# A change to a kernel

A Trainium2 kernel in raw Bass for eight cores. Each change is traced through the code before it is run; then its result is given, and at the end why.

## The inputs

From the reference program:

~~~python
D_MODEL = 2048
BATCH = 1
SEQ = 512
DEPTH = 1
CHUNK = 64
MIX_WIDTH = D_MODEL
HG_HEADS = 8
HG_HEAD_DIM = 128
HG_WIDTH = HG_HEADS * HG_HEAD_DIM
ATT_HEADS = 8
ATT_HEAD_DIM = 128
ATT_WIDTH = ATT_HEADS * ATT_HEAD_DIM
LEFT_CHUNKS = 8
BAND = (LEFT_CHUNKS + 1) * CHUNK
REL_CLIP = 128
D_FF = 5632
CONV_WIDTH = 3
PLE_DIM = 256
EPS = 1e-6
IN_SPLITS = (HG_WIDTH, HG_WIDTH, HG_WIDTH, HG_WIDTH, ATT_WIDTH, ATT_WIDTH, ATT_WIDTH)
IN_COLS = sum(IN_SPLITS)
kernel_name = "hybrid_hgrn2_chunkattn_convffn_ple"
_drawn_inputs = setup_inputs
def setup_inputs(seed: int = 0) -> dict:
    key = jax.random.key(seed)
    ks = jax.random.split(key, 20)
    f32 = jnp.float32
    nrm = lambda k, shape, s: jax.random.normal(k, shape, f32) * s
    return {
        "x": nrm(ks[0], (BATCH, SEQ, D_MODEL), 1.0),
        "p": nrm(ks[1], (DEPTH, BATCH, SEQ, PLE_DIM), 1.0),
        "norm_mix": 1.0 + nrm(ks[2], (DEPTH, D_MODEL), 0.02),
        "w_in": nrm(ks[3], (DEPTH, D_MODEL, IN_COLS), D_MODEL ** -0.5),
        "lb_logits": nrm(ks[4], (DEPTH + 1, HG_WIDTH), 0.5),
        "hg_norm": 1.0 + nrm(ks[5], (DEPTH, HG_HEAD_DIM), 0.02),
        "rel_bias": nrm(ks[6], (DEPTH, ATT_HEADS, 2 * REL_CLIP + 1), 0.5),
        "w_out": nrm(ks[7], (DEPTH, MIX_WIDTH, D_MODEL), MIX_WIDTH ** -0.5),
        "norm_ffn": 1.0 + nrm(ks[8], (DEPTH, D_MODEL), 0.02),
        "w_up": nrm(ks[9], (DEPTH, D_MODEL, 2 * D_FF), D_MODEL ** -0.5),
        "conv_w": nrm(ks[10], (DEPTH, CONV_WIDTH, 2 * D_FF), CONV_WIDTH ** -0.5),
        "conv_b": nrm(ks[11], (DEPTH, 2 * D_FF), 0.02),
        "w_down": nrm(ks[12], (DEPTH, D_FF, D_MODEL), D_FF ** -0.5),
        "norm_ple": 1.0 + nrm(ks[13], (DEPTH, D_MODEL), 0.02),
        "w_ple_gate": nrm(ks[14], (DEPTH, D_MODEL, D_MODEL), D_MODEL ** -0.5),
        "w_ple_proj": nrm(ks[15], (DEPTH, PLE_DIM, D_MODEL), PLE_DIM ** -0.5),
        "final_norm": 1.0 + nrm(ks[16], (D_MODEL,), 0.02),
    }
def setup_inputs(seed=0):
    import zlib
    import numpy as np
    out = dict(_drawn_inputs(seed))
    spreads = {}
    factors = {'norm_mix': 4.549,
     'hg_norm': 5.919,
     'norm_ffn': 12.469,
     'conv_b': 12.382,
     'norm_ple': 200.0,
     'final_norm': 24.528,
     'p': 8.0,
     'w_ple_gate': 8.0,
     'w_ple_proj': 8.0}
    for name, (base, spread) in spreads.items():
        noise = np.random.default_rng([zlib.crc32(name.encode()), seed]).standard_normal(out[name].shape)
        drawn = base * np.exp(spread * noise) if base else spread * noise
        out[name] = __import__('jax').numpy.asarray(drawn.astype(out[name].dtype))
    for name, factor in factors.items():
        out[name] = (out[name] * factor).astype(out[name].dtype)
    return out
~~~

## The kernel

This version passes the check below. Parts that the changes do not touch are left out, as marked.

~~~python
from contextlib import ExitStack
import concourse.bass as bass
from concourse import mybir
F32 = mybir.dt.float32
F32R = mybir.dt.float32r
U32 = mybir.dt.uint32
ALU = mybir.AluOpType
ACT = mybir.ActivationFunctionType
AX = mybir.AxisListType
CORES = 8
P = 128
S = 512
D = 2048
KT = D // P
HEADS = 8
OWN = S // CORES
HALO = 2
T = OWN + HALO
ST = S // P
HIST = S - P
Q0 = P - T
FFT = 5632 // P
# ... lines 23 to 25 left out
LEVELS = 8
GH = 4
# ... lines 28 to 42 stand in the diff
OF = []
_own = [(_kind, _c, _k) for _kind, _c in OWN_PARTS for _k in range(8)]
for (_kind, _h), _follow in zip([(_kind, _h) for _kind in "KF" for _h in range(HEADS)],
                                [(0, 0), (0, 4), (4, 0)] + [(2, 2), (3, 2), (2, 3)] * 2 + [(2, 2), (3, 2), (3, 0)] + [(0, 0)] * 4):
    for _k in range(2):
        OF.append((_kind, _h, _k))
        OF += [_own.pop(0) for _ in range(_follow[_k])]
assert not _own
for _kind, _count, _halves in [
        ("V", 4, 8),
        ("O", DC, KT // 2),
        ("U", 2 * UC, KT // 2),
        ("D", DC, FFT // 2),
        ("G", DC, KT // 2)]:
    for _c in range(_count):
        OF += [(_kind, _c, _k) for _k in range(_halves)]
        if (_kind, _c) == ("D", 0):
            OF += [("E", _e, _k) for _e in range(DC) for _k in range(PK // 2)]
FIRST, LAST = {}, {}
for _n, (_kind, _c, _) in enumerate(OF):
# ... lines 63 to 69 stand in the diff
    while left > 0:
        n += 1
# ... lines 72 to 75 left out
AQ_T = [at for kind, at, _ in OWN_TURNS if kind == "AQ"]
SC_AT, PT_AT = [], []
for _h in range(HEADS):
    SC_AT.append(max([LAST["K", _h] + 2, AQ_T[_h // GH] + 1] + [x + 2 for x in SC_AT[-1:]]))
    PT_AT.append(max([step_after(SC_AT[-1], 3.5)] + [x + 1 for x in PT_AT[-1:]]))
# ... lines 81 to 85 left out
H_SQUARED = [LAST["O", DC - 1] + 4, LAST["D", DC - 1] + 1]
H_TURN = {}
for _r, _kind in enumerate("OD"):
# ... lines 89 to 95 stand in the diff
    return ap.rearrange("p (b two m) -> p b two m", two=2, m=m)[:, :, 1, :]
def build(nc, xT, x_own, gains, w_all, lb_logits, hg_gain, bias_rows, halo_flag, conv, pT, masks, eye,
          gain_rows, outT):
    with ExitStack() as ctx:
        def sem(name):
            return ctx.enter_context(nc.semaphore(name))
        cursor = [(nc.sbuf_base + 63) // 64 * 64]
        def put(name, shape, dt=F32):
            size = 4
            for d in shape[1:]:
                size *= d
# ... lines 107 to 115 stand in the diff
        conv_c = put("conv_c", [P, 2 * FFT, 4])
        ones = put("ones", [P, P])
# ... lines 118 to 134 left out
        window_end, cursor[0] = cursor[0], window_at
        gain_row = put("gain_row", [P, D // 2])
        assert cursor[0] <= window_end
        cursor[0] = window_end
# ... lines 139 to 145 left out
        cursor[0] = score_at
        own_tok = [put(f"own_tok{i}", [P, S]) for i in range(2)]
        cursor[0] = score_at
# ... lines 149 to 154 left out
        cursor[0] = head_at
# ... lines 156 to 160 left out
        cursor[0] = score_at
        tap = [[put(f"tap{half}_{i}", [P, 4, OWN]) for i in range(3)] for half in range(2)]
# ... lines 163 to 167 left out
        assert cursor[0] <= head_end
        post_end = max(cursor[0], score_at + 2 * 4 * UW)
# ... lines 170 to 176 stand in the diff
        bias = put("bias", [P, HEADS, S])
        bias_end = cursor[0]
        cursor[0] = bias_at
# ... lines 180 to 183 left out
        cursor[0] = parts_at = bias_end - 2 * 4 * KT * T
# ... lines 185 to 187 left out
        cursor[0] = parts_at
        n_both = put("n_both", [P, KT, 2 * OWN], F32R)
# ... lines 190 to 196 stand in the diff
        xs_end = cursor[0]
        cursor[0] = xs_at
# ... lines 199 to 202 left out
        gate = put("gate", [P, HEADS, T])
        assert cursor[0] <= xs_end
# ... lines 205 to 218 stand in the diff
        late_row = put("late_row", [P, D // 2])
        assert cursor[0] <= xs_end
        cursor[0] = xs_end
        a_at = cursor[0]
        a_hi = put("a_hi", [P, KT, S], F32R)
        a_lo = put("a_lo", [P, KT, S], F32R)
# ... lines 225 to 232 stand in the diff
        unit_in = [sem(f"unit_in{i}") for i in range(RING + MORE + EARLY)]
        first_in = [sem(f"first_in{i}") for i in range(4)]
# ... lines 235 to 238 left out
        h_in = sem("h_in")
        row_in = sem("row_in")
# ... lines 241 to 245 left out
        ms_done = sem("ms_done")
        root_ready = sem("root_ready")
# ... lines 248 to 254 stand in the diff
        own_turned = sem("own_turned")
        own_ready = sem("own_ready")
# ... lines 257 to 283 left out
        y_att = sem("y_att")
        yh_ready = sem("yh_ready")
        yl_ready = sem("yl_ready")
        h_ready = sem("h_ready")
# ... lines 288 to 294 left out
        n_high = sem("n_high")
        n_ready = sem("n_ready")
# ... lines 297 to 302 stand in the diff
        f_ready = sem("f_ready")
        fh_ready = sem("fh_ready")
# ... lines 305 to 310 left out
        row_moved = sem("row_moved")
        row_applied = sem("row_applied")
# ... lines 313 to 315 left out
        slot_of, load_of, before = [], [], []
        last_in = {}
        for u in range(HALVES // 2):
            later = u - MIXER // 2
            if later < 0:
                i = u % RING
            elif later < EARLY:
                i = RING + MORE + later
            else:
                i = NEXT[(later - EARLY) % (RING + MORE)]
            before.append(last_in.get(i))
            load_of.append(1 if i not in last_in else load_of[last_in[i]] + 1)
            slot_of.append(i)
            last_in[i] = u
        def landed(n):
            if n < 4:
                return first_in[n], 16
            if n >= HALVES - 2:
                return last_in_half[n - HALVES + 2], 16
            return unit_in[slot_of[n // 2]], 16 * (load_of[n // 2] - (slot_of[n // 2] < 2))
# ... lines 336 to 341 stand in the diff
        @block.sync
        def _(sp):
            def load_x(i):
                sp.dma_start(xs[:, 2 * i:2 * i + 2, :], xT[:, 2 * i:2 * i + 2, :]).then_inc(x_in[i], 16)
            def load_half(n):
                sp.dma_start(raw(n), w_all[n // 2][:, n % 2 * HW:n % 2 * HW + HW]).then_inc(landed(n)[0], 16)
# ... lines 348 to 353 left out
                load_x(i)
            load_half(2)
# ... lines 356 to 364 stand in the diff
                    sp.wait_ge(half_done, FIRST["V", 3] + 2 * ((slot_of[u] - RING) // 2) + 2)
                if u == HALVES // 2 - 1:
                    load_half(2 * u)
                    load_half(2 * u + 1)
                else:
                    sp.dma_start(ring[slot_of[u]][:], w_all[u]).then_inc(unit_in[slot_of[u]], 16)
            for i in range(DC):
                cols = slice(S * i, S * i + S)
                sp.wait_ge(*((res_act, i + 1) if i < 2 else (res_dve, i - 1)))
                sp.dma_start(outT[:, cols], h[0:OWN, cols]).then_inc(stored, 16)
            sp.wait_ge(stored, 16 * DC)
        @block.gpsimd
        def _(pool):
# ... lines 378 to 380 left out
            for i, m in enumerate(POOL_SQ):
                pool.wait_ge(x_in[m // 2], 16)
                pool.wait_ge(sq_added[0], i + 1)
                nc.gpsimd.tensor_tensor(sq[0][:], xs[:, m, :], xs[:, m, :], ALU.mult).then_inc(sq_ready[0], 1)
                pool.wait_ge(sq_ready[0], i + 1)
                nc.gpsimd.tensor_tensor(sq_sum[0][:], sq_sum[0][:], sq[0][:], ALU.add).then_inc(sq_added[0], 1)
# ... lines 387 to 397 stand in the diff
                    pool.wait_ge(conv_ready, j + 1)
                    pool.wait_ge(silu_done, c + 1)
                    if c:
                        pool.wait_ge(fl_ready, c)
                    nc.gpsimd.tensor_tensor(f_tmp[:], silu[:], t2, ALU.mult).then_inc(f_ready, 1)
# ... lines 403 to 435 stand in the diff
                    act.wait_ge(sq_added[1], i)
                nc.scalar.activation(sq[1 + i % 2][:], xs[:, m, :], ACT.Square).then_inc(sq_ready[1], 1)
            def copy_own(i, kind, c):
                act.wait_ge(half_done, LAST[kind, c] + 1)
# ... lines 440 to 443 left out
                nc.scalar.activation(own_tok[i % 2][0:T, :], bank[2 + i % 2][0:T, :], ACT.Copy,
                                     scale=tok_rstd[0:T, ST:ST + 1]).then_inc(own_copied, 1)
            def take_own(i, kind, c):
                act.wait_ge(own_turned, i + 1)
                src = bank[6 + i % 2][:, 0:GH * T].rearrange("p (h t) -> p h t", t=T)
                if kind == "AQ":
                    inst = nc.scalar.activation(aq[:, GH * c:GH * c + GH, :], src, ACT.Copy)
                elif kind == "RQ":
                    act.wait_ge(q_zeroed, 1)
                    inst = nc.scalar.activation(qg[c][:].rearrange("p (h t) -> p h t", t=P)[:, :, Q0:P], src, ACT.Silu)
                else:
                    inst = nc.scalar.activation(gate[:, GH * c:GH * c + GH, :], src, ACT.Silu)
                inst.then_inc(own_ready, 1)
# ... lines 457 to 461 left out
            def copy_prob(hd):
                act.wait_ge(pt_done, hd + 1)
                nc.scalar.activation(prob_t[:, hd, :, :].rearrange("p j t -> p (j t)"), bank[5][:, 0:ST * T],
                                     ACT.Copy).then_inc(pt_copied, 1)
            def sigmoids(hd):
# ... lines 467 to 470 left out
                nc.scalar.activation(k_sig[:], f_pre[:], ACT.Sigmoid, scale=-1.0).then_inc(f_sigs, 1)
            def copy_values(c):
                if c:
                    act.wait_ge(mix_done, c)
                for j in (0, 2):
                    act.wait_ge(iv_done, (ST - 1) * c + j + 1)
                    nc.scalar.activation(iv[:, j, :], bank[j][:], ACT.Copy,
                                         scale=tok_rstd[:, j:j + 1]).then_inc(iv_act, 1)
            def copy_hist(g):
                act.wait_ge(hist_done, g + 1)
                for i in range(2):
                    nc.scalar.activation(
                        inter[:, GH * g + 2 * i:GH * g + 2 * i + 2, :, :].rearrange("p h j t -> p (h j t)"),
                        bank[4 + i][:, 0:2 * (ST - 1) * T], ACT.Copy).then_inc(hist_copied, 1)
# ... lines 485 to 487 left out
            def root_o(g):
                act.wait_ge(hg_ms, g + 1)
                nc.scalar.activation(o_rs[:, 0:GH * T], bank[7][:, 0:GH * T], ACT.Sqrt, bias=eps[:],
                                     scale=1.0 / P).then_inc(hg_root, 1)
            def copy_att(c):
# ... lines 493 to 496 left out
                nc.scalar.activation(dst[:, :, OWN:T], src[:, :, 0:HALO], ACT.Copy).then_inc(y_att, 1)
            def y_high(i):
                act.wait_ge(*((y_ready, i + 1) if i < 2 else (y_att, i - 1)))
                nc.scalar.activation(y_hi[:, GH * i:GH * i + GH, :], y[:, GH * i:GH * i + GH, :],
                                     ACT.Copy).then_inc(yh_ready, 1)
            def square_h(r, c, tokens):
                act.wait_ge(h_ready, DC * r + c + 1)
                nc.scalar.activation(h_sq[0:tokens, :], h[0:tokens, S * c:S * c + S], ACT.Square,
                                     accum_out=ssq[0:tokens, r, c:c + 1]).then_inc(h_squared, 1)
            def root_h(r, tokens):
                act.wait_ge(h_summed, r + 1)
                nc.scalar.activation(h_root[0:tokens, r:r + 1], ss[0:tokens, r:r + 1], ACT.Sqrt, bias=eps[0:tokens, :],
                                     scale=1.0 / D).then_inc(root_ready, 1)
            def stream_high(r, c):
                act.wait_ge(nf_ready, DC * r + c + 1)
                tiles = slice(4 * c, 4 * c + 4)
                dst = n_both[:, tiles, 0:OWN] if r else n_hi[:, tiles, :]
                nc.scalar.activation(dst, n_f[:, tiles, 0:OWN if r else T], ACT.Copy).then_inc(n_high, 1)
            def copy_u(j):
                act.wait_ge(half_done, LAST["U", j] + 1)
                if j >= 2:
                    act.wait_ge(u_turned, j - 1)
                if j == 0:
# ... lines 520 to 525 stand in the diff
                    act.wait_ge(f_ready, c)
                nc.scalar.activation(silu[:], tap[0][2][:], ACT.Silu).then_inc(silu_done, 1)
            def f_high(c):
                act.wait_ge(f_ready, c + 1)
                nc.scalar.activation(f_both[:, 4 * c:4 * c + 4, 0:OWN], f_tmp[:], ACT.Copy).then_inc(fh_ready, 1)
            def upper_gate(c):
                act.wait_ge(half_done, LAST["G", c] + 1)
                if c >= 2:
                    act.wait_ge(h_ready, 2 * DC + c - 1)
                nc.scalar.activation(g_sig[c % 2][0:OWN, :], bank[4 + c][OWN:2 * OWN, :], ACT.Copy).then_inc(gu_ready, 1)
            def sigmoid_gate(c):
# ... lines 537 to 542 left out
                else:
                    act.wait_ge(half_done, HALVES)
                    act.wait_ge(h_ready, 2 * DC + c - 1)
                    src = bank[4 + c][0:OWN, :]
                nc.scalar.activation(sig, src, ACT.Sigmoid, scale=h_rstd[0:OWN, 1:2]).then_inc(gs_ready, 1)
# ... lines 548 to 551 left out
            for m in range(KT):
                if m % 2 == 0:
                    act.wait_ge(x_in[m // 2], 16)
                nc.scalar.activation(a_hi[:, m, :], xs[:, m, :], ACT.Copy,
                                     scale=gain[:, 0, m:m + 1]).then_inc(nh_ready, 1)
# ... lines 557 to 572 left out
            act.dma_start(bias[0:T], bias_rows).then_inc(const_in, 16)
            act.dma_start(conv_c[:], conv).then_inc(const_in, 16)
# ... lines 575 to 578 left out
            nc.scalar.activation(root[:], bank[7][:], ACT.Sqrt, bias=eps[:], scale=1.0 / D)
            nc.scalar.activation(tok_root[:, 0:ST], bank[6][:, 0:2 * ST].rearrange("p (j two) -> p j two", two=2)[:, :, 0],
                                 ACT.Sqrt, bias=eps[:], scale=1.0 / D)
            nc.scalar.activation(tok_root[0:T, ST:ST + 1], bank[6][0:T, 2 * ST:2 * ST + 1],
                                 ACT.Sqrt, bias=eps[0:T, :], scale=1.0 / D).then_inc(root_ready, 1)
            for n in range(1, HALVES + 5):
# ... lines 585 to 590 left out
                for c in range(DC - 1):
                    if n == LAST["G", c] + 1:
# ... lines 593 to 599 stand in the diff
                    nc.scalar.activation(lb[:, 1:3, :], lb[:, 1:3, :], ACT.Exp).then_inc(lb_exp, 1)
                for i, (kind, at, c) in enumerate(OWN_TURNS):
                    if n == at + 1:
# ... lines 603 to 610 left out
                for g in range(2):
# ... lines 612 to 616 left out
                        root_o(g)
                    if n == REC_AT[g] + 3:
# ... lines 619 to 628 stand in the diff
                    act.dma_start(gain_row[:], gain_rows).then_inc(row_in, 16)
                for c in range(DC):
                    if n == LAST["O", c] + 1:
                        square_h(0, c, T)
                    if n == LAST["D", c] + 1:
                        square_h(1, c, OWN)
                for r in range(2):
                    if n == H_SQUARED[r] + 2:
                        root_h(r, (T, OWN)[r])
# ... lines 638 to 646 stand in the diff
                for c in range(DC):
                    if n == LAST["G", c] + (3 if c < DC - 1 else 1):
                        sigmoid_gate(c)
                    if n == LAST["G", c] + (7 if c < DC - 1 else 4):
# ... lines 651 to 654 left out
            for c in range(2):
                cols = slice(S * c, S * c + S)
                act.wait_ge(h_factored, 3)
                act.wait_ge(row_applied, c + 1)
                nc.scalar.activation(h[0:OWN, cols], out_row[c][0:OWN, :], ACT.Copy,
                                     scale=h_rstd[0:OWN, 2:3]).then_inc(res_act, 1)
        @block.vector
        def _(dve):
            steps = [0]
            def step(inst):
                steps[0] += 1
                inst.then_inc(dve_steps, 1)
            def settle():
# ... lines 668 to 675 stand in the diff
                nc.vector.scalar_tensor_tensor(a_lo[:, m, :], xs[:, m, :], gain[:, 0, m:m + 1],
                                               a_hi[:, m, :].bitcast(F32), ALU.mult, ALU.subtract).then_inc(nl_ready, 1)
            def lower_bounds():
                dve.wait_ge(const_in, 8 * 16)
                nc.vector.tensor_copy(halo_first[0:T, 0:HALO], ident[0:T, OWN:T])
                nc.vector.tensor_copy(halo_first[0:T, HALO:T], ident[0:T, 0:OWN]).then_inc(order_ready, 1)
                step(nc.vector.tensor_tensor(lb[:, 0, :], lbl[:, 0, :], lbl[:, 1, :], ALU.max))
                settle()
                nc.vector.tensor_tensor(lb[:, 1, :], lbl[:, 0, :], lb[:, 0, :], ALU.subtract)
                nc.vector.tensor_tensor(lb[:, 2, :], lbl[:, 1, :], lb[:, 0, :], ALU.subtract).then_inc(lb_step, 1)
                dve.wait_ge(lb_exp, 1)
                step(nc.vector.tensor_tensor(lb[:, 3, :], lb[:, 1, :], lb[:, 2, :], ALU.add))
# ... lines 688 to 690 left out
                step(nc.vector.tensor_tensor(lb[:, 4, :], lb[:, 1, :], lb[:, 3, :], ALU.mult))
# ... lines 692 to 694 left out
            def evac_tile(t, dst):
                dve.wait_ge(half_done, (LAST["K", t] if t < HEADS else LAST["F", t - HEADS]) + 1)
                if t > HEADS:
                    dve.wait_ge(f_prep, t - HEADS)
                nc.vector.tensor_tensor(dst[:], bank[t % 2][:], rstd[:], ALU.mult).then_inc(tile_read, 1)
# ... lines 700 to 703 left out
            def softmax(hd):
# ... lines 705 to 708 left out
                nc.vector.scalar_tensor_tensor(prob[b][0:T, :], bank[4][0:T, :], float(P) ** -0.5, bias[0:T, hd, :],
                                               ALU.mult, ALU.add).then_inc(sc_read, 1)
# ... lines 711 to 716 left out
                nc.vector.tensor_scalar(prob[b][0:T, :], prob[b][0:T, :], row_inv[0:T, b:b + 1], None,
                                        ALU.mult).then_inc(sc_prob, 1)
# ... lines 719 to 723 left out
            def decays(hd):
                g, at = hd // GH, hd % GH * P
# ... lines 726 to 735 left out
                nc.vector.scalar_tensor_tensor(k_hist[g][:, hd % GH, 1:HIST], k_sig[:, 1:HIST], rest,
                                               f_pre[:, 0:HIST - 1], ALU.mult, ALU.mult).then_inc(f_prep, 1)
            def halves(buf, m):
                return buf[:, 0:S].rearrange("p (b two m) -> p b two m", two=2, m=m)
            def level(g, lvl):
                q, k, f = qg[g], kg[g], fg[g]
                dve.wait_ge(lvl_done, LEVELS * g + lvl + 1)
                if lvl == 0:
                    dve.wait_ge(f_prep, GH * g + GH)
                    dve.wait_ge(own_ready, RQ_AT + g + 1)
                    nc.vector.tensor_tensor(q[:], q[:], f[:, 0:S], ALU.mult).then_inc(lvl_ready, 1)
# ... lines 747 to 760 left out
                nc.vector.tensor_tensor(f[:, nxt:nxt + nb // 2], f_m[:, :, 0], f_m[:, :, 1], ALU.mult).then_inc(lvl_ready, 1)
# ... lines 762 to 768 left out
            def copy_values(c):
                if c:
                    dve.wait_ge(mix_done, c)
                for j in (1, 3):
                    dve.wait_ge(*((iv_done, (ST - 1) * c + j + 1) if j < ST - 1 else (half_done, LAST["V", c] + 1)))
                    nc.vector.tensor_scalar(iv[:, j, :], bank[j][:], tok_rstd[:, j:j + 1], None,
                                            ALU.mult).then_inc(iv_dve, 1)
            def gate_o(g):
                dve.wait_ge(mix_done, g + 1)
                nc.vector.scalar_tensor_tensor(
                    o_gate[:, 0:GH * T], bank[6][:, 0:GH * T], hgn[:, 0:1],
                    gate[:, GH * g:GH * g + GH, :].rearrange("p h t -> p (h t)"), ALU.mult, ALU.mult).then_inc(hg_og, 1)
            def norm_o(g):
# ... lines 782 to 788 left out
                nc.vector.tensor_tensor(dst[:, :, OWN:T], src[:, :, 0:HALO], rs[:, :, 0:HALO], ALU.mult).then_inc(y_ready, 1)
            def y_low(i):
                dve.wait_ge(yh_ready, i + 1)
                cols = slice(GH * i, GH * i + GH)
                nc.vector.tensor_tensor(y_lo[:, cols, :], y[:, cols, :], y_hi[:, cols, :].bitcast(F32),
                                        ALU.subtract).then_inc(yl_ready, 1)
            def add_out(c):
                if c == 0:
                    dve.wait_ge(h_in, 16)
                dve.wait_ge(half_done, LAST["O", c] + 1)
                cols = h[0:T, S * c:S * c + S]
                nc.vector.tensor_tensor(cols, cols, bank[c][0:T, :], ALU.add).then_inc(h_ready, 1)
            def add_down(c):
                dve.wait_ge(half_done, LAST["D", c] + 1)
                cols = h[0:OWN, S * c:S * c + S]
                step(nc.vector.tensor_tensor(cols, cols, bank[4 + c][0:OWN, :], ALU.add))
                settle()
                nc.vector.tensor_tensor(cols, cols, bank[4 + c][OWN:2 * OWN, :], ALU.add).then_inc(h_ready, 1)
            def sum_h(r):
# ... lines 808 to 813 left out
                nc.vector.tensor_reduce(ss[0:tokens, r:r + 1], src, AX.X, ALU.add).then_inc(h_summed, 1)
            def factor_h(r):
                tokens = OWN if r else T
                dve.wait_ge(root_ready, r + 2)
                inst = nc.vector.reciprocal(h_rstd[0:tokens, r:r + 1], h_root[0:tokens, r:r + 1])
                if r == 0:
                    step(inst)
                    settle()
                    inst = nc.vector.tensor_tensor(h_rstd[0:T, 0:1], h_rstd[0:T, 0:1], flag[0:T, :], ALU.mult)
                inst.then_inc(h_factored, 1)
            def stream_gain(r, c):
# ... lines 825 to 829 left out
                if r == 0:
                    nc.vector.tensor_tensor(dst[:, :, 0:HALO], src[:, :, OWN:T], g.to_broadcast([P, 4, HALO]), ALU.mult)
                    nc.vector.tensor_tensor(dst[:, :, HALO:T], src[:, :, 0:OWN], g.to_broadcast([P, 4, OWN]),
                                            ALU.mult).then_inc(nf_ready, 1)
                else:
                    nc.vector.tensor_tensor(dst[:, :, 0:OWN], src, g.to_broadcast([P, 4, OWN]), ALU.mult).then_inc(nf_ready, 1)
            def stream_low(r, c):
                dve.wait_ge(n_high, DC * r + c + 1)
                tiles = slice(4 * c, 4 * c + 4)
                hi, lo = (n_both[:, tiles, 0:OWN], n_both[:, tiles, OWN:]) if r else (n_hi[:, tiles, :], n_lo[:, tiles, :])
                nc.vector.tensor_tensor(lo, n_f[:, tiles, 0:OWN if r else T], hi.bitcast(F32), ALU.subtract).then_inc(n_ready, 1)
            def taps(j):
                c, half = divmod(j, 2)
                dve.wait_ge(u_turned, j + 1)
# ... lines 844 to 850 stand in the diff
            def sum_gate(c):
                dve.wait_ge(gu_ready, c + 1)
                sig = g_sig[c % 2][0:OWN, :]
                nc.vector.tensor_tensor(sig, sig, bank[4 + c][0:OWN, :], ALU.add).then_inc(gate_summed, 1)
            def apply_gate(c):
                dve.wait_ge(gs_ready, c + 1)
                dve.wait_ge(half_done, LAST["E", c] + 1)
                sig = g_sig[c % 2][0:OWN, :]
                step(nc.vector.tensor_tensor(sig, sig, bank[c][0:OWN, :], ALU.mult))
                settle()
                cols = h[0:OWN, S * c:S * c + S]
                nc.vector.tensor_tensor(cols, cols, sig, ALU.add).then_inc(h_ready, 1)
            nc.vector.memset(sq_sum[1][:], 0.0).then_inc(sq_added[1], 1)
            def add_square(i):
                dve.wait_ge(sq_ready[1], i + 1)
                dve.wait_ge(sq_added[1], i + 1)
                nc.vector.tensor_tensor(sq_sum[1][:], sq_sum[1][:], sq[1 + i % 2][:], ALU.add).then_inc(sq_added[1], 1)
# ... lines 868 to 880 left out
            nc.vector.tensor_tensor(sq_sum[1][:], sq_sum[1][:], sq_sum[0][:], ALU.add).then_inc(sq_added[1], 1)
# ... lines 882 to 890 left out
            for n in range(1, HALVES + 5):
# ... lines 892 to 894 left out
                for c in range(DC):
                    if n == LAST["O", c] + 1:
                        add_out(c)
                    if n == LAST["D", c] + 1:
# ... lines 899 to 905 left out
                    stream_gain(*H_TURN[n - 1])
                if n - 3 in H_TURN:
# ... lines 908 to 914 stand in the diff
                for g in range(2):
                    if LEVEL_AT[g] < n <= LEVEL_AT[g] + LEVELS:
# ... lines 917 to 933 left out
                for r in range(2):
                    if n == H_SQUARED[r] + 1:
                        sum_h(r)
# ... lines 937 to 943 stand in the diff
                    nc.vector.tensor_tensor(p_lo[:], p_own[:], p_hi[:].bitcast(F32), ALU.subtract).then_inc(pl_ready, 1)
                for c in range(DC):
                    if n == LAST["G", c] + 1 and c < DC - 1:
                        sum_gate(c)
                    if n == LAST["G", c] + (5 if c < DC - 1 else 3):
# ... lines 949 to 952 left out
            cols = slice(2 * S, 3 * S)
            dve.wait_ge(row_moved, 1)
            dve.wait_ge(row_applied, 3)
            nc.vector.tensor_scalar(h[0:OWN, cols], out_row[2][0:OWN, :], h_rstd[0:OWN, 2:3], None,
                                    ALU.mult).then_inc(res_dve, 1)
            cols = slice(3 * S, 4 * S)
            nc.vector.scalar_tensor_tensor(h[0:OWN, cols], h[0:OWN, cols], h_rstd[0:OWN, 2:3], row_gain(DC - 1),
                                           ALU.mult, ALU.mult).then_inc(res_dve, 1)
        @block.tensor
# ... lines 962 to 968 stand in the diff
                if k == 0 and t >= 2:
                    pe.wait_ge(tile_read, t - 1)
# ... lines 971 to 998 left out
            def own_columns(n, k, out, x_hi, x_lo, t0, t1, tiles, ready=None):
                for kk in range(2):
# ... lines 1001 to 1004 left out
                    nc.tensor.matmul(out, x_hi[:, kt, t0:t1], hi, start=kt == 0, stop=False)
                    nc.tensor.matmul(out, x_lo[:, kt, t0:t1], hi, start=False, stop=False)
                    mm = nc.tensor.matmul(out, x_hi[:, kt, t0:t1], lo, start=False, stop=kt == tiles - 1)
# ... lines 1008 to 1019 left out
                return mm
# ... lines 1021 to 1028 stand in the diff
                    mm = window_values(n, i, k)
                elif kind in ("AQ", "RQ", "OG"):
# ... lines 1031 to 1038 left out
                elif kind == "U":
                    if k == 0:
                        pe.wait_ge(*((u_copied, i - 1) if i >= 2 else (h_ready, i + 1)))
                    mm = own_columns(n, k, bank[i % 2][0:T, :], n_hi, n_lo, 0, T, KT, (n_ready, 0) if i == 0 else None)
                elif kind == "D":
                    mm = paired_columns(n, k, bank[4 + i], f_both, FFT, (fl_ready, 0) if i == 0 else None)
# ... lines 1045 to 1051 stand in the diff
                        mm = paired_columns(n, k, bank[4 + i], n_both, KT, (n_ready, DC) if i == 0 else None)
                    else:
                        mm = own_columns(n, k, bank[4 + i][0:OWN, :], n_both[:, :, 0:OWN], n_both[:, :, OWN:], 0, OWN, KT)
                mm.then_inc(half_done, 1)
            def window_norm():
                pe.wait_ge(sq_added[1], len(ACT_SQ) + 2)
                nc.tensor.matmul(bank[7][:], ones[:], sq_sum[1][:], start=True, stop=True)
                for j in range(ST + 1):
                    cols = slice(j * P, (j + 1) * P) if j < ST else slice(S - T, S)
                    mm = nc.tensor.matmul(bank[6][0:cols.stop - cols.start, 2 * j:2 * j + 2], sq_sum[1][:, cols],
# ... lines 1062 to 1085 left out
            def level(g, lvl):
# ... lines 1087 to 1096 left out
                for c in range(GH):
                    cols = slice(c * P, (c + 1) * P)
# ... lines 1099 to 1105 left out
            def history(g):
# ... lines 1107 to 1112 left out
                for i in range(GH):
                    for j in range(ST - 1):
                        at = (i % 2 * (ST - 1) + j) * T
# ... lines 1116 to 1147 left out
            def turn_h(r, c):
                tokens = (T, OWN)[r]
                pe.wait_ge(h_ready, DC * r + c + 1)
                if r == 0 and c == 0:
                    pe.wait_ge(y_att, 2)
# ... lines 1153 to 1157 left out
            def sort_tokens():
                pe.wait_ge(h_squared, DC)
                pe.wait_ge(order_ready, 1)
                nc.tensor.matmul(bank[4][0:T, S - DC:S], halo_first[0:T, :], ssq[0:T, 0, :], start=True,
# ... lines 1162 to 1168 stand in the diff
                mm.then_inc(u_turned, 1)
            for n in range(HALVES):
# ... lines 1171 to 1177 left out
                for i, (_, at, _) in enumerate(OWN_TURNS):
                    if n == at:
# ... lines 1180 to 1199 left out
def kernel(x, p, norm_mix, w_in, lb_logits, hg_norm, rel_bias, w_out, norm_ffn,
# ... lines 1201 to 1209 left out
    WIDTH = HEADS * P
    def tiles(part, hd):
        at = part * WIDTH + hd * P
# ... lines 1213 to 1254 left out
    for core in range(CORES):
# ... lines 1256 to 1278 left out
~~~

## The check

Each version is built for the chip and then run in the instruction-level simulator with its race detector on. The run must end, and the outputs must be finite and agree with the reference within bounds. A version can fail by a data race, a semaphore race, a deadlock, NaN or inf, wrong values, a read of memory that it has not written, or a refusal by the build. The simulator fills memory that was never written with NaN and refuses most reads of bytes that still belong to an earlier tile.

## Change 1, to the kernel above

~~~diff
--- before.py
+++ after.py
@@ -28,15 +28,15 @@
 POOL_SQ = list(range(0, KT, 2))
 ACT_SQ = list(range(1, KT, 2))
 SQ_AFTER = [5, 12]
-RING = 4
+RING = 5
 QUARTERS = 8
 MORE = QUARTERS + 1
-NEXT = [12, 0, 1, 4, 5, 2, 6, 7, 3, 8, 9, 10, 11]
+NEXT = [13, 1, 2, 5, 6, 3, 7, 8, 4, 9, 10, 0, 11, 12]
 EARLY = 3
 UW = 2048
 HW = UW // 2
-NSPLIT = 4
-AHEAD = NSPLIT - 1
+NHIGH = 6
+AHEAD = NHIGH - 1
 DC = D // S
 UC = FFT // 4
 OWN_PARTS = [("AQ", 0), ("AQ", 1), ("OG", 0), ("OG", 1), ("RQ", 0), ("RQ", 1)]
@@ -63,7 +63,6 @@
     FIRST.setdefault((_kind, _c), _n)
     LAST[_kind, _c] = _n
 HALVES = len(OF)
-SHARED = FIRST["E", 0]
 MIXER = FIRST["O", 0]
 def step_after(n, us):
     left = us
@@ -89,7 +88,6 @@
     for _c in range(DC):
         H_TURN[LAST[_kind, _c] + (3 if _c < DC - 1 else 2)] = (_r, _c)
 assert LEVEL_AT[0] + LEVELS <= LEVEL_AT[1] and LEVEL_AT[1] + LEVELS <= REC_AT[0]
-LOW_DVE = 3 * HW // 4
 def level_offset(m):
     return 1024 - 1024 // m
 def odd_blocks(ap, m):
@@ -107,9 +105,19 @@
             off = cursor[0]
             cursor[0] += (size + 31) // 32 * 32
             return nc.alloc_sbuf_tensor_at(name, shape, dt, offset=off)
-        ring = [put(f"ring{i}", [P, UW]) for i in range(RING)]
-        w_hi = [put(f"w_hi{i}", [P, HW], F32R) for i in range(NSPLIT)]
-        w_lo = [put(f"w_lo{i}", [P, HW], F32R) for i in range(NSPLIT)]
+        ring, low_ring = [], []
+        def put_unit(name):
+            at = cursor[0]
+            raw_unit = put(name, [P, UW])
+            cursor[0] = at
+            return raw_unit, put(f"{name}_lo", [P, UW], F32R)
+        def add_unit(name):
+            raw_unit, low_unit = put_unit(name)
+            ring.append(raw_unit)
+            low_ring.append(low_unit)
+        for i in range(RING):
+            add_unit(f"ring{i}")
+        w_hi = [put(f"w_hi{i}", [P, HW], F32R) for i in range(NHIGH)]
         tok_root = put("tok_root", [P, ST + 1])
         tok_rstd = put("tok_rstd", [P, ST + 1])
         gain = put("gain", [P, 4, KT])
@@ -170,7 +178,7 @@
         cursor[0] = score_at
         n_f = put("n_f", [P, KT, T])
         cursor[0] = score_at
-        early = [put(f"early{i}", [P, UW]) for i in range(2)]
+        early = [put_unit(f"early{i}") for i in range(2)]
         assert cursor[0] <= head_end
         cursor[0] = head_end
         bias_at = cursor[0]
@@ -190,7 +198,7 @@
         assert cursor[0] <= bias_end
         cursor[0] = parts_at - 4 * UW
         assert cursor[0] >= post_end
-        middle = put("middle", [P, UW])
+        middle = put_unit("middle")
         cursor[0] = bias_end
         xs_at = cursor[0]
         xs = put("xs", [P, KT, S])
@@ -205,14 +213,14 @@
         cursor[0] = late_at
         aq = put("aq", [P, HEADS, T])
         cursor[0] = xs_at
-        early.insert(0, put("early2", [P, UW]))
+        early.insert(0, put_unit("early2"))
         cursor[0] = xs_at
-        h = put("h", [P, D])
         out_row_at = cursor[0]
         f_both = put("f_both", [P, FFT, 2 * OWN], F32R)
         f_tmp = put("f_tmp", [P, 4, OWN])
         p_hi = put("p_hi", [P, PK, OWN], F32R)
         p_lo = put("p_lo", [P, PK, OWN], F32R)
+        h = put("h", [P, D])
         assert cursor[0] <= xs_end
         cursor[0] = out_row_at
         out_row = [put(f"out_row{c}", [P, S]) for c in range(DC - 1)]
@@ -225,8 +233,10 @@
         a_end = cursor[0]
         for i in range(QUARTERS):
             cursor[0] = a_at + i % 2 * (a_end - a_at) // 2 + i // 2 * 4 * UW
-            ring.append(put(f"ring{RING + i}", [P, UW]))
-        ring += [middle] + early
+            add_unit(f"ring{RING + i}")
+        for raw_unit, low_unit in [middle] + early:
+            ring.append(raw_unit)
+            low_ring.append(low_unit)
         cursor[0] = a_end
         assert cursor[0] <= nc.sbuf_usable_end, (cursor[0], nc.sbuf_usable_end)
         bank = [ctx.enter_context(nc.psum_tensor(f"bank{i}", [P, S], F32)) for i in range(8)]
@@ -248,7 +258,6 @@
         rstd_ready = sem("rstd_ready")
         hi_ready = sem("hi_ready")
         lo_ready = sem("lo_ready")
-        lo_pool = sem("lo_pool")
         half_done = sem("half_done")
         tile_read = sem("tile_read")
         own_copied = sem("own_copied")
@@ -297,6 +306,7 @@
         u_copied = sem("u_copied")
         u_turned = sem("u_turned")
         taps_ready = sem("taps_ready")
+        last_tap = sem("last_tap")
         pool_steps = sem("pool_steps")
         conv_ready = sem("conv_ready")
         silu_done = sem("silu_done")
@@ -336,6 +346,9 @@
         def raw(n):
             at = n % 2 * HW
             return ring[slot_of[n // 2]][:, at:at + HW]
+        def low_part(n):
+            at = n % 2 * HW
+            return low_ring[slot_of[n // 2]][:, at:at + HW]
         def row_gain(c):
             return (gain_row, late_row)[c // 2][0:OWN, c % 2 * S:c % 2 * S + S]
         block = ctx.enter_context(nc.Block())
@@ -356,9 +369,7 @@
             load_half(3)
             for u in range(2, HALVES // 2):
                 if before[u] is not None:
-                    sp.wait_ge(lo_ready, 2 * before[u] + 2)
-                    if 2 * before[u] >= SHARED:
-                        sp.wait_ge(lo_pool, 2 * before[u] + 2 - SHARED)
+                    sp.wait_ge(half_done, 2 * before[u] + 2)
                 elif slot_of[u] >= RING + QUARTERS:
                     sp.wait_ge(y_ready, 2)
                 elif u >= RING:
@@ -387,11 +398,9 @@
             for j in range(2 * UC):
                 c, half = divmod(j, 2)
                 t0, t1, t2 = (tap[half][i][:] for i in range(3))
-                at = 4 * j
                 pool.wait_ge(taps_ready, j + 1)
-                nc.gpsimd.tensor_tensor(t1, t1, t0, ALU.add)
-                nc.gpsimd.tensor_tensor(t2, t2, conv_c[:, at:at + 4, 3:4].to_broadcast([P, 4, OWN]),
-                                        ALU.add).then_inc(pool_steps, 1)
+                nc.gpsimd.tensor_tensor(t1, t1, t0, ALU.add).then_inc(pool_steps, 1)
+                pool.wait_ge(last_tap, j + 1)
                 pool.wait_ge(pool_steps, j + 1)
                 nc.gpsimd.tensor_tensor(t2, t2, t1, ALU.add).then_inc(conv_ready, 1)
                 if half:
@@ -403,33 +412,23 @@
                     pool.wait_ge(fh_ready, c + 1)
                     nc.gpsimd.tensor_tensor(f_both[:, 4 * c:4 * c + 4, OWN:], f_tmp[:],
                                             f_both[:, 4 * c:4 * c + 4, 0:OWN].bitcast(F32), ALU.subtract).then_inc(fl_ready, 1)
-            for n in range(SHARED, HALVES + 4):
-                if n == FIRST["G", 1]:
-                    pool.wait_ge(row_in, 16)
-                    pool.wait_ge(half_done, LAST["D", DC - 1] + 1)
-                    pool.wait_ge(lo_pool, n - SHARED)
-                    nc.gpsimd.tensor_copy(late_row[0:OWN, :], gain_row[OWN:2 * OWN, :]).then_inc(row_moved, 1)
+            pool.wait_ge(row_in, 16)
+            pool.wait_ge(half_done, LAST["D", DC - 1] + 1)
+            nc.gpsimd.tensor_copy(late_row[0:OWN, :], gain_row[OWN:2 * OWN, :]).then_inc(row_moved, 1)
+            for c in range(DC - 1):
+                cols = slice(S * c, S * c + S)
+                if c == DC - 2:
                     pool.wait_ge(row_moved, 1)
-                for c in range(DC - 1):
-                    if n == LAST["G", c] + 12:
-                        cols = slice(S * c, S * c + S)
-                        pool.wait_ge(row_in, 16)
-                        if c == DC - 2:
-                            pool.wait_ge(row_moved, 1)
-                        pool.wait_ge(h_ready, 2 * DC + c + 1)
-                        nc.gpsimd.tensor_tensor(out_row[c][0:OWN, :], h[0:OWN, cols], row_gain(c),
-                                                ALU.mult).then_inc(row_applied, 1)
-                if n < HALVES:
-                    pool.wait_ge(hi_ready, n + 1)
-                    nc.gpsimd.tensor_tensor(w_lo[n % NSPLIT][:, LOW_DVE:], raw(n)[:, LOW_DVE:],
-                                            w_hi[n % NSPLIT][:, LOW_DVE:].bitcast(F32), ALU.subtract).then_inc(lo_pool, 1)
+                pool.wait_ge(h_ready, 2 * DC + c + 1)
+                nc.gpsimd.tensor_tensor(out_row[c][0:OWN, :], h[0:OWN, cols], row_gain(c),
+                                        ALU.mult).then_inc(row_applied, 1)
         @block.scalar
         def _(act):
             def high(n):
                 act.wait_ge(*landed(n))
-                if n >= NSPLIT:
-                    act.wait_ge(half_done, n - NSPLIT + 1)
-                nc.scalar.activation(w_hi[n % NSPLIT][:], raw(n), ACT.Copy).then_inc(hi_ready, 1)
+                if n >= NHIGH:
+                    act.wait_ge(half_done, n - NHIGH + 1)
+                nc.scalar.activation(w_hi[n % NHIGH][:], raw(n), ACT.Copy).then_inc(hi_ready, 1)
             def square(m):
                 i = ACT_SQ.index(m)
                 if i >= 2:
@@ -520,6 +519,16 @@
                     act.wait_ge(h_factored, 1)
                 nc.scalar.activation(u_tok[j % 2][0:T, :], bank[j % 2][0:T, :], ACT.Copy,
                                      scale=h_rstd[0:T, 0:1]).then_inc(u_copied, 1)
+            def tap_last(j):
+                c, half = divmod(j, 2)
+                act.wait_ge(taps_ready, j + 1)
+                if c:
+                    act.wait_ge(*((silu_done, c) if half == 0 else (f_ready, c)))
+                for k in range(4):
+                    at = 4 * j + k
+                    inst = nc.scalar.activation(tap[half][2][:, k, :], bank[2 + half][:, k * T + HALO:(k + 1) * T],
+                                                ACT.Identity, bias=conv_c[:, at, 3:4], scale=conv_c[:, at, 2:3])
+                inst.then_inc(last_tap, 1)
             def silu_gate(c):
                 act.wait_ge(conv_ready, 2 * c + 1)
                 if c:
@@ -593,7 +602,7 @@
                         upper_gate(c)
                 if n - 2 in H_TURN:
                     stream_high(*H_TURN[n - 2])
-                if 3 < n < HALVES - AHEAD:
+                if 6 < n + AHEAD < HALVES and n > 1:
                     high(n + AHEAD)
                 if n == LB_AT:
                     act.wait_ge(lb_step, 1)
@@ -619,10 +628,10 @@
                         y_high(g)
                     if n == ATT_AT[g] + 1:
                         copy_att(g)
+                        if g:
+                            act.wait_ge(y_att, 2)
+                            act.dma_start(h[0:T, :], x_own).then_inc(h_in, 16)
                         y_high(2 + g)
-                if n == MIXER:
-                    act.wait_ge(lo_ready, MIXER + 2)
-                    act.dma_start(h[0:T, :], x_own).then_inc(h_in, 16)
                 if n == FIRST["V", 2]:
                     act.wait_ge(tile_read, 2 * HEADS)
                     act.wait_ge(lvl_masked, 2 * LEVELS)
@@ -638,9 +647,11 @@
                 for j in range(2 * UC):
                     if n == LAST["U", j] + 1:
                         copy_u(j)
-                    if j % 2 == 0 and n == LAST["U", j] + 6:
+                    if n == LAST["U", j] + 6:
+                        tap_last(j)
+                    if j % 2 == 0 and n == LAST["U", j] + 10:
                         silu_gate(j // 2)
-                    if j % 2 == 1 and n == LAST["U", j] + 7:
+                    if j % 2 == 1 and n == LAST["U", j] + 11:
                         f_high(j // 2)
                 if n == LAST["O", 1]:
                     nc.scalar.activation(p_hi[:], p_own[:], ACT.Copy).then_inc(ph_ready, 1)
@@ -668,8 +679,7 @@
                 dve.wait_ge(dve_steps, steps[0])
             def low(n):
                 dve.wait_ge(hi_ready, n + 1)
-                cols = slice(0, LOW_DVE if n >= SHARED else HW)
-                nc.vector.tensor_tensor(w_lo[n % NSPLIT][:, cols], raw(n)[:, cols], w_hi[n % NSPLIT][:, cols].bitcast(F32),
+                nc.vector.tensor_tensor(low_part(n), raw(n), w_hi[n % NHIGH][:].bitcast(F32),
                                         ALU.subtract).then_inc(lo_ready, 1)
             def window_low(m):
                 dve.wait_ge(nh_ready, m + 1)
@@ -844,7 +854,7 @@
                 if c:
                     dve.wait_ge(*((silu_done, c) if half == 0 else (f_ready, c)))
                 u = bank[2 + half][:, 0:4 * T].rearrange("p (m t) -> p m t", t=T)
-                for i in range(3):
+                for i in range(2):
                     inst = nc.vector.tensor_tensor(tap[half][i][:], u[:, :, i:i + OWN],
                                                    conv_c[:, 4 * j:4 * j + 4, i:i + 1].to_broadcast([P, 4, OWN]), ALU.mult)
                 inst.then_inc(taps_ready, 1)
@@ -908,7 +918,7 @@
                     stream_low(*H_TURN[n - 3])
                 if n == LAST["D", DC - 1] + 1:
                     low(n + AHEAD - 1)
-                if 3 < n < HALVES - AHEAD and n != LAST["D", DC - 1]:
+                if 6 < n + AHEAD < HALVES and n > 1 and n != LAST["D", DC - 1]:
                     low(n + AHEAD)
                 if n == LB_AT:
                     lower_bounds()
@@ -937,7 +947,7 @@
                     if n == H_SQUARED[r] + 3:
                         factor_h(r)
                 for j in range(2 * UC):
-                    if n == LAST["U", j] + 4:
+                    if n == LAST["U", j] + 5:
                         taps(j)
                 if n == LAST["O", 1]:
                     dve.wait_ge(ph_ready, 1)
@@ -962,7 +972,7 @@
         def _(pe):
             def parts(n, kk, width):
                 cols = slice(kk * width, (kk + 1) * width)
-                return w_hi[n % NSPLIT][:, cols], w_lo[n % NSPLIT][:, cols]
+                return w_hi[n % NHIGH][:, cols], low_part(n)[:, cols]
             def window_tile(n, kind, i, k):
                 t = i + (HEADS if kind == "F" else 0)
                 out = bank[t % 2][:]
@@ -1021,8 +1031,6 @@
             def half_unit(n):
                 kind, i, k = OF[n]
                 pe.wait_ge(lo_ready, n + 1)
-                if n >= SHARED:
-                    pe.wait_ge(lo_pool, n - SHARED + 1)
                 if kind in "KF":
                     mm = window_tile(n, kind, i, k)
                 elif kind == "V":
@@ -1045,7 +1053,7 @@
                 elif kind == "E":
                     if i == 0:
                         pe.wait_ge(pl_ready, 1)
-                    pe.wait_ge(*((u_copied, 2 * UC - 1 + i) if i < 2 else (taps_ready, 2 * UC - 3 + i)))
+                    pe.wait_ge(*((u_copied, 2 * UC - 1 + i) if i < 2 else (last_tap, 2 * UC - 3 + i)))
                     mm = own_columns(n, k, bank[i][0:OWN, :], p_hi, p_lo, 0, OWN, PK)
                 else:
                     if i < DC - 1:
@@ -1162,7 +1170,7 @@
                                  stop=True).then_inc(h_sorted, 1)
             def turn_u(j):
                 pe.wait_ge(u_copied, j + 1)
-                pe.wait_ge(*((taps_ready, j - 1) if j >= 2 else (h_ready, 2 + j + 1)))
+                pe.wait_ge(*((last_tap, j - 1) if j >= 2 else (h_ready, 2 + j + 1)))
                 for k in range(4):
                     mm = nc.tensor.transpose(bank[2 + j % 2][:, k * T:(k + 1) * T], u_tok[j % 2][0:T, k * P:(k + 1) * P],
                                              ident[0:T, 0:T])
~~~

### Trace

1. Hunks in order.
- Constants: RING 4 to 5, NEXT has 14 entries, NSPLIT becomes NHIGH = 6, AHEAD 3 to 5. SHARED and LOW_DVE go.
- Memory: each unit gets an F32R alias `low_ring` at its own bytes, and w_lo goes. `middle` and `early` become pairs. `h` moves from the head of the xs region to after p_lo.
- Semaphores: lo_pool out, last_tap in. `low_part` is added.
- SP: refill waits on half_done instead of lo_ready/lo_pool.
- Pool: one add per j leaves; the split of low goes; the row tail is straightened.
- ACT: high's depth, `tap_last`, a later `h` DMA, later silu and f_high.
- DVE: low in place, two taps instead of three, taps at +5.
- PE: low_part; lo_pool waits gone; E and turn_u wait on last_tap.

2. Space. Before: 4·8192 + 4·4096 + 4·4096 = 65536 bytes per partition. After: 5·8192 + 6·4096 = 65536. The total is the same. In xs (16·512·4 = 32768): f_both 44·128·4 = 22528, f_tmp 1024, p_hi and p_lo 512 each, so h starts at 24576 and ends at 32768. `assert cursor[0] <= xs_end` holds with nothing to spare.

3. Slots. NEXT holds 0..13 once each. The ring has 5 + 8 + 1 + 3 = 17 entries and unit_in has 5 + 9 + 3 = 17. K and F give 32 halves, own parts 48, V 32: MIXER = 112. Units 0..55 use u % 5, units 56..58 use slots 14..16, unit 59 uses 13 (middle), unit 60 uses slot 1 (before = 51), unit 62 uses slot 5. Slots 5..12 are quarters of 8192 bytes, four per 32768-byte half of `a`. Unit 62 waits FIRST["V", 3] + 2, after tiles 0..3 are used, since each V half covers two tiles.

4. Can the in-place low destroy raw bytes still needed? `low(n)` waits `hi_ready, n + 1`, so ACT has read raw(n). Its output and first input are the same bytes element for element, so the shifted-overlap hazard of a 2-port mode does not arise; `tensor_tensor` has no 2-port mode, as the Trainium skill states under "VectorE: DVE Perf Modes". PE waits `lo_ready, n + 1`. Refill waits `half_done, 2 * before[u] + 2`, meaning both halves of the unit were multiplied, which follows ACT's and DVE's use. Closed.

5. Depth of high. At iteration n, high(n+5) waits half_done ≥ n+5-6+1 = n, the same rhythm as the old n+3-4+1. The old condition began at n = 4 with high(7); the new begins at n = 2 with high(7). Halves 0..6 therefore come from unchanged lines, left out. At L = LAST["D",3], DVE skips low(L+5), then does low(L+5) and low(L+6) at L+1: order kept, nothing lost. The end condition n+5 < HALVES reaches the last half.

6. Does the deeper lead deadlock against loads? Unit u in the mixer waits half_done 2u-8. ACT at n needs u = (n+5)//2, thus at most n-3. Safe. At n = 107 ACT asks for half 112, unit 56, which waits `y_ready, 2`; formerly this came at 109. Must root_o(1) come before 107 on ACT? V1 ends at half 95, and the recurrence's steps hang on REC_AT, whose definition is left out. The visible `REC_AT[g] + 3` beside root_o places the chain a few halves after REC_AT; with V1 ending at 95 there are about eleven halves of room. No printed line shows a cycle.

7. The h DMA. Formerly it waited for early2's low, because h sat on early2's 8192 bytes. Now early2 covers 0..8191 of xs and h 24576..32767, so that wait is no longer needed for early2. Does h overwrite gate or another mixer buffer in xs? The DMA is issued at ATT_AT[1] + 1 after `act.wait_ge(y_att, 2)`, so attention's matmuls are finished. gate is last read by gate_o(1), before norm_o(1) raises y_ready to 2; y_high(1), which waits `y_ready, 2`, stands on the same ACT queue, and V2 and V3 lie between the recurrence and the last attention. The exact position of y_high(1) and the buffers of the left-out lines are not printed. add_out still waits `h_in, 16`.

8. f_both now covers early2's bytes. Its first writer, f_high(0), follows f_ready 1, which follows U, after O consumed halves 112 and 113. Slots 14..16 are never refilled. out_row (6144 bytes) and late_row (4096) lie in f_both; Pool waits `half_done, LAST["D", DC - 1] + 1` before writing, so D is finished with it.

9. tap_last. Input `k*T+2 : (k+1)*T` is 64 columns, equal to the old u[:, :, 2:66]. scale is conv_c index 2, bias index 3, at = 4j+k: the same arithmetic as tap plus bias. Both are [P,1] fp32 pointers, the output is [P,64] in SBUF, the input PSUM; ScalarE may read it. conv_c's DMA is ordered through DVE's taps_ready, since DVE already depends on it.

10. Can ACT and DVE collide on bank 2 or 3? The Trainium skill, under "PSUM — Partial Sum Buffer", makes even two reads of one bank and quadrant an error. ACT waits `taps_ready, j + 1`, incremented on DVE's second tap. PE's turn_u(j) waits last_tap j-1, meaning tap_last(j-2), the former user of that bank. E with i = 2, 3 waits 21 and 22, and j = 20, 21 give exactly these. Closed.

11. Reuse of tap buffers. For c ≥ 1, half 0 waits silu_done c and half 1 waits f_ready c, on both DVE and ACT. silu_done follows conv_ready, so Pool has finished t0, t1 and t2. Pool's final add waits last_tap for ACT's t2 and pool_steps for its own t1; one increment per j matches j + 1.

12. Timetable, U units 8 halves apart, L = LAST["U",0]. taps(0) L+5, tap_last(0) L+6, silu(0) L+10, taps(1) L+13, tap_last(1) L+14, f_high(0) L+19, tap_last(2) L+22, silu(1) L+26 with f_ready 1, tap_last(3) L+30. Each wait names something earlier. At the end f_high(10) falls at LU+11, while D0 needs its tiles 40..43 only at LU+21. No cycle.

13. Pool tail. row_in, D's end, the copy, then c = 0, 1, 2 with `h_ready, 2 * DC + c + 1`; c = 2 waits row_moved before late_row. No one waits on Pool for lo any more: PE, SP and DVE all lost that wait together.

14. Weighing. No fault follows from the printed lines. The riskiest access is the h DMA into bytes shared with mixer buffers, held by `act.wait_ge(y_att, 2)` and ACT's earlier y_high(1); after it comes the y_ready wait of unit 56 at the longer lead. The forecast is that the version passes.

Verdict before the run: it passes the check (chance of passing: 80 in 100).

### Result

The version passed the check. It also gave the right result on a Trainium2 chip.

## Why change 1 passed

A near version failed with a data race:

~~~text
PsumBankConflict: PSUM bank conflict (core 0): DVE READ(bank2) and the earlier Activation READ(bank2) both use PSUM bank 2, partitions 0-31, and nothing orders them: the earlier instruction is Activation instruction #285 and engine DVE is only synchronized with Activation instructions through #281.
Prior Instruction I-1574 : ACT Activation out=[dt.float32@tap0_2_110_set+192:[[256, 128], [1, 64]]] in=[dt.float32@bank2_set+200:[[512, 128], [1, 64]], dt.float32@conv_c_68_set+15:[[352, 128], [1, 1]], dt.float32@conv_c_68_set+14:[[352, 128], [1, 1]], 0] func=ActivationFunctionType.Identity  update:S[last_tap]++1
[cut]
~~~

From that version to this one:

~~~diff
--- before.py
+++ after.py
@@ -522,5 +522,5 @@
             def tap_last(j):
                 c, half = divmod(j, 2)
-                act.wait_ge(u_turned, j + 1)
+                act.wait_ge(taps_ready, j + 1)
                 if c:
                     act.wait_ge(*((silu_done, c) if half == 0 else (f_ready, c)))
@@ -648,5 +648,5 @@
                     if n == LAST["U", j] + 1:
                         copy_u(j)
-                    if n == LAST["U", j] + 5:
+                    if n == LAST["U", j] + 6:
                         tap_last(j)
                     if j % 2 == 0 and n == LAST["U", j] + 10:
@@ -1054,7 +1054,5 @@
                     if i == 0:
                         pe.wait_ge(pl_ready, 1)
-                    pe.wait_ge(*((u_copied, 2 * UC - 1 + i) if i < 2 else (taps_ready, 2 * UC - 3 + i)))
-                    if i >= 2:
-                        pe.wait_ge(last_tap, 2 * UC - 3 + i)
+                    pe.wait_ge(*((u_copied, 2 * UC - 1 + i) if i < 2 else (last_tap, 2 * UC - 3 + i)))
                     mm = own_columns(n, k, bank[i][0:OWN, :], p_hi, p_lo, 0, OWN, PK)
                 else:
@@ -1173,7 +1171,5 @@
             def turn_u(j):
                 pe.wait_ge(u_copied, j + 1)
-                pe.wait_ge(*((taps_ready, j - 1) if j >= 2 else (h_ready, 2 + j + 1)))
-                if j >= 2:
-                    pe.wait_ge(last_tap, j - 1)
+                pe.wait_ge(*((last_tap, j - 1) if j >= 2 else (h_ready, 2 + j + 1)))
                 for k in range(4):
                     mm = nc.tensor.transpose(bank[2 + j % 2][:, k * T:(k + 1) * T], u_tok[j % 2][0:T, k * P:(k + 1) * P],
~~~

`tap_last` could most easily have broken this version. It gives ScalarE its own read of bank 2 or 3, while DVE's `taps(j)` reads the same bank for the first two taps. What keeps the two reads apart is `act.wait_ge(taps_ready, j + 1)`, since `taps_ready` is incremented on DVE's second multiply, `i = 1`.

The near version waited with `act.wait_ge(u_turned, j + 1)`. DVE's `taps` waits for the same count, so both engines were released by PE's transposes and neither waited for the other.

The message fits. Its Activation reads bank2 at +200 = 3·66 + 2, writes tap0_2 at +192 = 3·64, and takes conv_c at +15 and +14. That is `tap_last(0)` with k = 3. DVE was synchronized with Activation only through #281, while this read is #285. The DVE instruction is not printed; it is likely a multiply of `taps(0)`.

The rule is that two engines must not be in one PSUM bank and quadrant unordered, reads included. Both the message and the Trainium skill's page "PSUM — Partial Sum Buffer" say so, and that page reports collisions on silicon for ScalarE reads against VectorE reads. On a chip the near version itself is not run.

The trace in hindsight. The forecast was right, and step 10 decided it: it asked whether ACT and DVE collide on bank 2 or 3 and closed that with `taps_ready, j + 1`, the line the near version lacked.

Step 13 is false in "PE, SP and DVE all lost that wait together". Outside Pool's own waits, only PE and SP waited on `lo_pool`; DVE's `low(n)` waited on `hi_ready` and merely had its columns split.

Step 6 rested on the left-out definition of `REC_AT`, and step 7 on the unprinted position of `y_high(1)` and on unprinted buffers. The pass settles both doubts for the checked run: unit 56's earlier wait on `y_ready` did not deadlock, and the `h` DMA was not reported as a race.

To carry over. When part of a PSUM read moves to a second engine, check that one engine's read waits for the other's completion count; a shared wait on the producer leaves the two reads unordered, and reads of one bank and quadrant conflict too.
